# A change to a kernel

A Trainium2 kernel in Tile. Each change is traced through the code before it is run; then its result is given, and at the end why.

## The inputs

From the reference program:

~~~python
D_MODEL = 2048
BATCH = 1
SEQ = 128
DEPTH = 1
DEC_BATCH = 1
DEC_SEQ = 512
PAST_LEN = 256
GRID_W = 64
N_HEADS_A = 8
HEAD_K = 128
HEAD_V = 128
WIDTH_A = N_HEADS_A * HEAD_V
N_GROUPS_B = 8
GROUP_C = 128
WIDTH_B = N_GROUPS_B * GROUP_C
MIX_WIDTH = WIDTH_A + WIDTH_B
SGU_CHUNK = 128
DELTA_CHUNK = 64
SHORT_CONV = 5
FFN_CONV = 3
D_FF = 5632
N_MOD = 6
EPS = 1e-6
QK_WIDTH = N_HEADS_A * HEAD_K
QKV_WIDTH = 2 * QK_WIDTH + WIDTH_A
IN_OFFSETS = (QKV_WIDTH, QKV_WIDTH + WIDTH_A, QKV_WIDTH + WIDTH_A + 2 * N_HEADS_A,
              QKV_WIDTH + WIDTH_A + 4 * N_HEADS_A, QKV_WIDTH + WIDTH_A + 4 * N_HEADS_A + WIDTH_B)
P_IN = QKV_WIDTH + WIDTH_A + 4 * N_HEADS_A + 2 * WIDTH_B
kernel_name = "hybrid_gdn_gmlp_flow_step"
_first_inputs = setup_inputs
_narrow_inputs = setup_inputs
~~~

The reference program's inputs, by name, type and shape:

~~~text
x_prompt: float32 [1, 128, 2048]
x_sample: float32 [1, 512, 2048]
state_fwd: float32 [1, 1, 8, 128, 128]
state_bwd: float32 [1, 1, 8, 128, 128]
c: float32 [1, 2048]
c_ctx: float32 [2048]
w_ada: float32 [1, 2048, 12288]
b_ada: float32 [1, 12288]
norm1_w: float32 [1, 2048]
w_in: float32 [1, 2048, 6176]
conv_a_w: float32 [1, 1, 5, 3072]
a_log: float32 [1, 2, 8]
dt_bias: float32 [1, 2, 8]
gdn_norm_w: float32 [1, 128]
sgu_norm_w: float32 [1, 1024]
sgu_w: float32 [1, 8, 128, 128]
sgu_b: float32 [1, 8, 128]
w_out: float32 [1, 2048, 2048]
norm2_w: float32 [1, 2048]
w_up: float32 [1, 2048, 11264]
ffn_conv_w: float32 [1, 3, 3, 11264]
ffn_conv_b: float32 [1, 11264]
w_down: float32 [1, 5632, 2048]
final_norm_w: float32 [2048]
~~~

## The kernel

This version passes the check below. Parts that the changes do not touch are left out, as marked.

~~~python
from contextlib import ExitStack
import concourse.bass as bass
import concourse.tile as tile
from concourse import mybir
from concourse._compat import with_exitstack
F32 = mybir.dt.float32
F32R = mybir.dt.float32r
AF = mybir.ActivationFunctionType
ALU = mybir.AluOpType
PSUM = bass.MemoryType.PSUM
DRAM = bass.MemoryType.DRAM
D = 2048
KD = 16
TL, TC = 512, 128
T = TL + TC
HALF = 320
H = 8
NF = 44
EPS = 1e-6
CTX_OFF = 516
CONV_LEN = 644
ROWS, GW = 8, 64
NPAR = 5
LOG = False
PACK = (("ident", 128), ("b_ada", 6 * KD), ("n1w", KD), ("n2w", KD), ("fnw", KD), ("dmask", 256), ("a_log", 16),
        ("dt_bias", 16), ("i16", 16), ("rmask", 2), ("lv", 32), ("nl32", 32), ("i32", 32), ("conv_a", 120),
        ("gdn_w", 1), ("sgu_nw", 8))
class Light:
    def __init__(self, gen, deps=(), lat=0.0):
        self.gen, self.deps, self.lat = gen, deps, lat
        self.ready, self.done = None, None
class Weave:
    def __init__(self):
        self.t = 0.0
        self.lights = []
    def add(self, gen, deps=(), lat=0.0):
        x = Light(gen, deps, lat)
        self.lights.append(x)
        return x
    def _ready(self, x):
        if x.ready is None:
            if any(d.done is None for d in x.deps):
                return None
            x.ready = max([self.t if not x.deps else 0.0] + [d.done for d in x.deps]) + x.lat
        return x.ready
    def _advance(self, x):
        try:
            pe, lat = next(x.gen)
            self.t += pe
            x.ready = self.t + lat
        except StopIteration:
            x.done = self.t
            self.lights.remove(x)
    def poll(self):
        again = True
        while again:
            again = False
            for x in self.lights:
                r = self._ready(x)
                if r is not None and r <= self.t:
                    self._advance(x)
                    again = True
                    break
    def heavy(self, cost):
        self.t += cost
        self.poll()
    def finish(self, *xs):
        t0 = self.t
        while any(x.done is None for x in xs):
            rs = [(self._ready(x), n) for n, x in enumerate(self.lights)]
            r, n = min((r, n) for r, n in rs if r is not None)
            self.t = max(self.t, r)
            self._advance(self.lights[n])
        if LOG and self.t > t0 + 0.5:
            print(f"forced: {t0:.1f} -> {self.t:.1f}")
class Mark:
    def __init__(self, done=None):
        self.done = done
@with_exitstack
def hybrid_step_kernel(ctx: ExitStack, tc: tile.TileContext, i, o):
    nc = tc.nc
    V, S, G, PE, SY = nc.vector, nc.scalar, nc.gpsimd, nc.tensor, nc.sync
    ctx.enter_context(tc.manual_schedule())
    const = ctx.enter_context(tc.tile_pool(name="const", bufs=1))
    actp = ctx.enter_context(tc.tile_pool(name="act", bufs=16))
    wp = ctx.enter_context(tc.tile_pool(name="w", bufs=3))
    dram = ctx.enter_context(tc.tile_pool(name="dram", bufs=1, space=DRAM))
    psA = ctx.enter_context(tc.tile_pool(name="psA", bufs=2, space=PSUM))
    ps1 = ExitStack()
    psG = ps1.enter_context(tc.tile_pool(name="psG", bufs=3, space=PSUM))
    psB = ps1.enter_context(tc.tile_pool(name="psB", bufs=1, space=PSUM))
    wv = Weave()
    def gbank():
        return psG.tile([128, 512], F32, tag="g", name="g")
    def cload(name, shape):
        t = const.tile(shape, F32, name=name)
        SY.dma_start(out=t, in_=i[name])
        return t
    reqs = []
    def want(src, n):
        reqs.append((src, n))
    KP = 512
    for e in range(8):
        want(i["w_sv0"][e], KP)
        if e >= 3:
            want(i["w_h"][e - 3, 0], KP)
    for j in range(NPAR):
        want(i["w_h"][j, 1], KP)
    for m in range(NPAR, 32):
        for hf in range(2):
            want(i["w_h"][m, hf], KP)
    for ci in range(2):
        for pc in range(8):
            want(i["w_sv12"][ci, pc], 272)
    for nm, n in (("w_u", 8), ("w_out", KD)):
        for m in range(n):
            for hf in range(2):
                want(i[nm][m, hf], KP)
    for g in range(NF // 4):
        for n in range(4):
            for m in (2 * (4 * g + n), 2 * (4 * g + n) + 1):
                for hf in range(2):
                    want(i["w_up"][m, hf], KP)
            if n == 0 and g:
                for dp in range(8):
# ... lines 126 to 130 left out
    def load_to(r):
        while nxt["raw"] <= min(r, len(reqs) - 1):
            src, n = reqs[nxt["raw"]]
            raw = wp.tile([128, 1024], F32, tag="wraw", name="wraw")
            SY.dma_start(out=raw[:, :2 * n], in_=src)
            raws[nxt["raw"]] = raw
            nxt["raw"] += 1
    def conv_to(p):
        while nxt["conv"] <= min(p, 2 * len(reqs) - 1):
# ... lines 140 to 143 left out
            hi = wp.tile([128, KP], F32R, tag="whi", name="whi", bufs=4)
            lo = wp.tile([128, KP], F32R, tag="wlo", name="wlo", bufs=4)
# ... lines 146 to 150 left out
            nxt["conv"] += 1
    def piece():
        p = nxt["use"]
        nxt["use"] += 1
        conv_to(p + 2)
        load_to(p // 2 + 2)
        return pieces.pop(p)
    def new_act(k):
        return (actp.tile([128, T + 2], F32R, tag="ahi", name=f"ahi{k}"),
                actp.tile([128, T + 2], F32R, tag="alo", name=f"alo{k}"))
    def split(src, k):
        hi, lo = new_act(k)
        S.activation(out=hi[:, :T], in_=src, func=AF.Copy)
        V.tensor_tensor(out=lo[:, :T], in0=src, in1=hi[:, :T].bitcast(F32), op=ALU.subtract)
        return hi, lo
    def mm3(outs, wh, wl, xs, first, last, ext=0):
        for n, (a, b) in enumerate(((wl, xs[0]), (wh, xs[1]), (wh, xs[0]))):
            for hh in range(2):
                c = slice(hh * HALF, (hh + 1) * HALF + hh * ext)
                PE.matmul(out=outs[hh], lhsT=a, rhs=b[:, c], start=first and n == 0, stop=last and n == 2)
    def kprod(outs, acts, k0, k1, first, last, ext=0):
        for k in range(k0, k1):
            if k % 4 == 0:
                hi, lo = piece()
            c = slice(k % 4 * 128, (k % 4 + 1) * 128)
            mm3(outs, hi[:, c], lo[:, c], acts[k], first and k == k0, last and k == k1 - 1, ext)
            yield 0.82
    def pa_tile():
        pt = psA.tile([128, 2, 512], F32, tag="pA", name="pA")
        return pt, [pt[:, 0, :HALF], pt[:, 1, :HALF]]
    def proj(acts, k0=0, k1=KD, after=None):
        pt, outs = pa_tile()
        for k, c in enumerate(kprod(outs, acts, k0, k1, True, True), k0):
            wv.heavy(c)
            if after is not None:
                after(k)
        return pt
    c_pad = cload("c_pad", [128, KD, 32])
    S.activation(out=c_pad, in_=c_pad, func=AF.Silu)
    mods = const.tile([128, 6, KD, 2], F32, name="mods")
    scm = const.tile([128, 2, KD, 2], F32, name="scm")
    CH = [[(0, 2 * e), (0, 2 * e + 1), (1, 2 * e), (1, 2 * e + 1)] for e in range(8)]
# ... lines 193 to 197 left out
    cs = {}
    def ada_load_to(p, pool, last):
        while acur["n"] <= min(p, last):
            n = acur["n"]
            w = pool.tile([128, 2, 512], F32, tag="wada", name="wada")
            SY.dma_start(out=w, in_=i["w_ada"][n // 8, n % 8].rearrange("p (a b) -> p a b", a=2))
            aw[n] = w
            acur["n"] += 1
    def ada_piece(pa, ch, pc):
        w = aw.pop(ch * 8 + pc)
        for a in range(2):
            k = pc * 2 + a
            r = 32 * (k % 4)
            PE.matmul(out=pa[r:r + 32, :], lhsT=c_pad[:, k, :], rhs=w[:, a, :],
                      start=k < 4, stop=k >= 12, skip_group_check=True)
    def ada_finish(pa, ch, pool):
        asb = pool.tile([128, 512], F32, tag="asb", name="asb")
        S.activation(out=asb, in_=pa, func=AF.Copy)
        def rest():
# ... lines 217 to 220 left out
            am = pool.tile([128, 4, 2], F32, tag="am", name="am")
# ... lines 222 to 237 left out
    def ada_light(ch0, ch1, pool, spool, gap):
        for ch in range(ch0, ch1):
            pa = psB.tile([128, 512], F32, tag="pa", name="pa")
            for pc in range(8):
                ada_load_to(ch * 8 + pc + 1, pool, ch1 * 8 - 1)
                ada_piece(pa, ch, pc)
                yield 0.43, gap
            rest = ada_finish(pa, ch, spool)
            yield 0.0, 1.5
            rest()
            yield 0.43, gap
    def bcast_row(cols, get):
        a, b = get(), get()
        for c in range(5):
            PE.matmul(out=a[:, c * 128:(c + 1) * 128] if c < 4 else b[:, :128],
                      lhsT=cols[:, c:c + 1].to_broadcast([128, 128]), rhs=cs["ident"],
                      start=True, stop=True)
        return a, b
    def col_sums(acc, get):
        ps = get()
        for c in range(5):
            PE.matmul(out=ps[:, c:c + 1], lhsT=acc[:, c * 128:(c + 1) * 128], rhs=cs["ones"][:, 0:1],
                      start=True, stop=True)
        return ps
    def rsqrt5(ps, scale, eps, pool):
        r = pool.tile([128, 5], F32, tag="rs", name="rs")
        V.tensor_scalar(out=r, in0=ps[:, 0:5], scalar1=scale, scalar2=eps, op0=ALU.mult, op1=ALU.add)
        r2 = pool.tile([128, 5], F32, tag="rs2", name="rs2")
        G.tensor_tensor(out=r2, in0=r, in1=cs["mhalf"][:, 0:5], op=ALU.pow)
        return r2
    def sumsq(acc, src, first, pool, tag="sq"):
        if first:
            S.activation(out=acc, in_=src, func=AF.Square)
        else:
            sq = pool.tile([128, T], F32, tag=tag, name="sq")
            S.activation(out=sq, in_=src, func=AF.Square)
            V.tensor_tensor(out=acc, in0=acc, in1=sq, op=ALU.add)
    svss = const.tile([128, 5, 3], F32, name="svss")
    def sv_outs(n, get):
        a0, _ = pa_tile()
        a1, _ = pa_tile()
        g = get()
        return [a0[:, 0, :n], a0[:, 1, :n], a1[:, 0, :n], a1[:, 1, :n], g[:, :n]]
    def sv_k(outs, k, acts, wts, n):
        hi, lo = wts
        for t in range(5):
            tk = slice(t * 128, (t + 1) * 128)
            xh, xl = acts[k][0][:, tk], acts[k][1][:, tk]
            PE.matmul(out=outs[t], lhsT=xh, rhs=lo, start=k == 0, stop=False)
            PE.matmul(out=outs[t], lhsT=xh, rhs=hi, start=False, stop=False)
            PE.matmul(out=outs[t], lhsT=xl, rhs=hi, start=False, stop=k == KD - 1)
            yield 3 * n / 2400.0
    def sv_finish(outs, ci, col0, n, skip, get):
        for t in range(5):
            g = get()[:, :n]
            S.activation(out=g, in_=outs[t][:, skip:skip + n], func=AF.Gelu_apprx_tanh)
            G.dma_start(out=svd[:, t, col0:col0 + n], in_=g)
            S.activation(out=outs[t][:, skip:skip + n], in_=g, func=AF.Square, accum_out=svss[:, t, ci:ci + 1])
    mixd = dram.tile([KD, 128, T], F32, name="mixd")
    svd = dram.tile([128, 5, 1024], F32, name="svd")
    gcd = dram.tile([80, 128], F32, name="gcd")
    pard = dram.tile([NPAR, 128, 2, HALF], F32, name="pard")
    lbd = dram.tile([2, 128, 160], F32, name="lbd")
    abr = const.tile([128, 5, 32], F32, name="abr")
    hs = []
    with tc.tile_pool(name="start", bufs=1) as sp, tc.tile_pool(name="start2", bufs=2) as sp2, \
            tc.tile_pool(name="start7", bufs=6) as sp7:
        xs, xq = [], []
        for q in range(4):
            t = sp.tile([128, 4, T], F32, name=f"xq{q}")
            SY.dma_start(out=t, in_=i["xT"][:, q * 4:(q + 1) * 4, :])
            xq.append(t)
        pk = const.tile([128, sum(n for _, n in PACK)], F32, name="pk")
        SY.dma_start(out=pk, in_=i["pk"])
# ... lines 312 to 319 left out
        for nm, v, n in (("ones", 1.0, 128), ("half", 0.5, 8), ("mhalf", -0.5, 8)):
            cs[nm] = const.tile([128, n], F32, name=nm)
            V.memset(cs[nm], v)
        acc = sp.tile([128, T], F32, name="acc")
# ... lines 324 to 327 left out
        pa0 = psB.tile([128, 512], F32, tag="pa", name="pa")
        for pc in range(2):
# ... lines 330 to 333 left out
        bcs = sp.tile([128, T], F32, name="bcs")
        V.tensor_copy(out=bcs[:, :TL], in_=bc[0])
        V.tensor_copy(out=bcs[:, TL:], in_=bc[1][:, :TC])
        for k in range(2):
            V.tensor_tensor(out=xs[k], in0=xs[k], in1=bcs, op=ALU.mult)
        def modulate_k(k):
            x = xs[k]
            if k > 1:
                V.tensor_tensor(out=x, in0=x, in1=bcs, op=ALU.mult)
            for seg, r in ((slice(0, TL), 0), (slice(TL, T), 1)):
                V.tensor_scalar(out=x[:, seg], in0=x[:, seg], scalar1=scm[:, 0, k, r:r + 1],
                                scalar2=mods[:, 0, k, r:r + 1], op0=ALU.mult, op1=ALU.add)
            hs.append(split(x, k))
        pend = []
        outs = None
        def half_tile(j):
            pt, po = pa_half()
            for _ in kprod(po, hs, 0, 8, True, True):
                yield
            par = wp.tile([128, 1024], F32, tag="wraw", name="par")[:, 0:T].rearrange("p (a b) -> p a b", a=2)
            for hh in range(2):
                S.activation(out=par[:, hh, :], in_=pt[hh][:, :HALF], func=AF.Copy)
            G.dma_start(out=pard[j], in_=par)
        def pa_half():
            pt = [gbank(), gbank()]
            return pt, [p[:, :HALF] for p in pt]
        gq = []
        def g0():
            gq.append(0)
            return xq[3].rearrange("p a b -> p (a b)")[:, 480 * len(gq) - 480:480 * len(gq)]
        def sv_stage(e):
            for a in range(2):
                wts = piece()
                for _ in sv_k(outs, 2 * e + a, hs, wts, KP):
                    yield
            if e == 7:
                for t in range(5):
                    V.tensor_copy(out=abr[:, t, :], in_=outs[t][:, 0:32])
                sv_finish(outs, 0, 0, 480, 32, g0)
            if e >= 3:
                yield from half_tile(e - 3)
        def work(n):
            for _ in range(n):
                while pend:
                    if next(pend[0], 1) is None:
                        break
                    pend.pop(0)
        for e in range(8):
            pa = psB.tile([128, 512], F32, tag="pa", name="pa") if e else pa0
# ... lines 383 to 401 left out
    for nm in ("gc", "neg", "es", "egl", "beta"):
        gate[nm] = const.tile([128, 5, 2, H], F32, name=nm)
    dmask = cs["dmask"]
    def gates(gp):
        tri = hp.tile([128, 10, 128], F32, tag="DT", name="tri")[:, 0:4, :]
        G.dma_start(out=tri, in_=i["tri"])
        alog, dtb = cs["a_log"], cs["dt_bias"]
        yield 0.0, 0.0
        a = gp.tile([128, 5, 16], F32, name="a")
        V.tensor_tensor(out=a, in0=abr[:, :, 0:16], in1=dtb.unsqueeze(1).to_broadcast([128, 5, 16]),
                        op=ALU.add)
        e = gp.tile([128, 5, 16], F32, name="e")
        S.activation(out=e, in_=a, func=AF.Abs)
        S.activation(out=e, in_=e, func=AF.Exp, scale=-1.0)
        z = gp.tile([128, 5, 16], F32, name="z")
        V.tensor_scalar(out=z, in0=e, scalar1=2.0, scalar2=None, op0=ALU.add)
        V.reciprocal(out=z, in_=z)
        V.tensor_tensor(out=z, in0=z, in1=e, op=ALU.mult)
        z2 = gp.tile([128, 5, 16], F32, name="z2")
        V.tensor_tensor(out=z2, in0=z, in1=z, op=ALU.mult)
        p = gp.tile([128, 5, 16], F32, name="p")
        V.tensor_scalar(out=p, in0=z2, scalar1=1.0 / 17, scalar2=None, op0=ALU.mult)
        for n in (15, 13, 11, 9, 7, 5, 3):
            V.scalar_tensor_tensor(out=p, in0=p, scalar=1.0 / n, in1=z2, op0=ALU.add, op1=ALU.mult)
        V.scalar_tensor_tensor(out=p, in0=p, scalar=1.0, in1=z, op0=ALU.add, op1=ALU.mult)
        V.tensor_scalar(out=a, in0=a, scalar1=0.0, scalar2=None, op0=ALU.max)
        V.scalar_tensor_tensor(out=a, in0=p, scalar=2.0, in1=a, op0=ALU.mult, op1=ALU.add)
        S.activation(out=alog, in_=alog, func=AF.Exp)
        gl = gp.tile([128, 5, 2, H], F32, name="gl")
        V.scalar_tensor_tensor(out=gl.rearrange("p c d h -> p c (d h)"), in0=a, scalar=-1.0,
                               in1=alog.unsqueeze(1).to_broadcast([128, 5, 16]),
                               op0=ALU.mult, op1=ALU.mult)
        b = gate["beta"].rearrange("p c d h -> p c (d h)")
        S.activation(out=b, in_=abr[:, :, 16:32], func=AF.Exp, scale=-1.0)
        V.tensor_scalar(out=b, in0=b, scalar1=1.0, scalar2=None, op0=ALU.add)
        V.reciprocal(out=b, in_=b)
        yield 0.0, 9.0
        ps = gbank()
        pv = [ps[:, j * 80:(j + 1) * 80].rearrange("p (c d h) -> p c d h", c=5, d=2) for j in range(3)]
        for d in range(2):
            PE.matmul(out=pv[0][:, :, d, :], lhsT=tri[:, d, :], rhs=gl[:, :, d, :], start=True, stop=True)
            PE.matmul(out=pv[1][:, :, d, :], lhsT=tri[:, 2 + d, :], rhs=gl[:, :, d, :], start=True, stop=True)
        PE.matmul(out=pv[2], lhsT=cs["ones"], rhs=gl, start=True, stop=True)
        V.tensor_copy(out=gate["gc"], in_=pv[0])
        ghc = gp.tile([128, H, 5, 2], F32, name="ghc")
        for d in range(2):
            V.tensor_copy(out=ghc[:, :, :, d], in_=gate["gc"][:, :, d, :].rearrange("p c h -> p h c"))
        S.activation(out=gate["neg"], in_=pv[0], func=AF.Exp)
        V.tensor_scalar(out=gate["neg"], in0=gate["neg"], scalar1=-1.0, scalar2=None, op0=ALU.mult)
        S.activation(out=gate["es"], in_=pv[1], func=AF.Exp)
        S.activation(out=gate["egl"], in_=pv[2], func=AF.Exp)
        yield 1.1, 2.5
        pt = gbank()
        PE.transpose(out=pt[:80, :128], in_=ghc.rearrange("p h c d -> p (h c d)"), identity=cs["ident"])
        gr = hp.tile([128, 128], F32, tag="sqk", name="gr")[:80, :]
        V.tensor_copy(out=gr, in_=pt[:80, :128])
        G.dma_start(out=gcd, in_=gr)
        yield 0.1, 0.0
    hd = ExitStack()
    hp = hd.enter_context(tc.tile_pool(name="hd", bufs=1))
    hp2 = hd.enter_context(tc.tile_pool(name="hd2", bufs=2))
# ... lines 463 to 465 left out
    for n in range(2):
        pd = hp.tile([128, 648], F32, name=f"pad{n}")
        G.memset(pd, 0.0)
        pads.append(pd)
    UF = hp.tile([128, 10, 128], F32, name="UF")
    G.memset(UF, 0.0)
    T64 = hp.tile([128, 5, 64], F32, name="T64")
    G.memset(T64, 0.0)
    npad = [0]
    def off(c):
        return c * 128 if c < 4 else CTX_OFF
    def blk(b):
        return slice(32 * b, 32 * b + 32)
# ... lines 479 to 482 left out
    def load_part(j):
        t = wp.tile([128, 1024], F32, tag="wraw", name="part")[:, 0:T].rearrange("p (a b) -> p a b", a=2)
        SY.dma_start(out=t, in_=pard[j])
        return t
    def out_gate(pt, sg, j):
        src = pt[:, :, :HALF]
        if j < NPAR:
            part = load_part(j)
            yield 0.0, 3.0
            V.tensor_tensor(out=part, in0=src, in1=part, op=ALU.add)
            src = part
        S.activation(out=sg.rearrange("p (a b) -> p a b", a=2), in_=src, func=AF.Silu)
        yield 0.0, 0.0
    def conv(pt, idx, dst, j):
        part = None
        if j < NPAR:
# ... lines 499 to 507 left out
        yield 0.0, 1.0
        V.tensor_scalar(out=dst, in0=pd[:, 0:CONV_LEN], scalar1=cw[:, idx, 0:1], scalar2=None, op0=ALU.mult)
        for tp in range(1, 5):
            V.scalar_tensor_tensor(out=dst, in0=pd[:, tp:tp + CONV_LEN], scalar=cw[:, idx, tp:tp + 1],
                                   in1=dst, op0=ALU.mult, op1=ALU.add)
            yield 0.0, 0.8
        S.activation(out=dst, in_=dst, func=AF.Silu)
    dload = {}
    def delta_load(h):
        S0 = hp.tile([128, 2, 128], F32, tag="S0", name="S0")
        G.dma_start(out=S0, in_=i["states"][:, h].rearrange("d p e -> p d e"))
        R = hp.tile([128, 10, 128], F32, tag="R", name="R")
        G.dma_start(out=R, in_=gcd[10 * h:10 * h + 10, :].rearrange("u t -> (u t)").unsqueeze(0)
                    .to_broadcast([128, 1280]).rearrange("p (u t) -> p u t", u=10))
        dload[h] = (S0, R)
    def delta(h, KQ, Vt, sg, vfree, tails):
        gch, negh = gate["gc"][:, :, :, h], gate["neg"][:, :, :, h]
        esh, eglh, beh = gate["es"][:, :, :, h], gate["egl"][:, :, :, h], gate["beta"][:, :, :, h]
        S0, R = dload.pop(h)
        Kt = hp.tile([128, 5, 128], F32, tag="Kt", name="Kt")
        Vn = hp.tile([128, 5, 128], F32, tag="Vn", name="Vn")
        pk, pc = gbank(), gbank()
        for c in range(5):
            PE.transpose(out=pk[:, c * 128:(c + 1) * 128] if c < 4 else pc[:, 0:128],
                         in_=KQ[:, 0, off(c):off(c) + 128], identity=cs["ident"])
        V.tensor_copy(out=Kt[:, 0:4, :], in_=pk.rearrange("p (c t) -> p c t", c=4))
        V.tensor_copy(out=Kt[:, 4, :], in_=pc[:, 0:128])
        pv = gbank()
        ovs = [pv[:, c * 128:(c + 1) * 128] if c < 4 else pc[:, 128:256] for c in range(5)]
        for c in range(5):
            PE.transpose(out=ovs[c], in_=Vt[:, off(c):off(c) + 128], identity=cs["ident"])
        vfree.done = wv.t
        ssk = hp.tile([128, 5], F32, tag="ssk", name="ssk")
        sqk = hp.tile([128, 128], F32, tag="sqk", name="sqk")
        for c in range(5):
            S.activation(out=sqk, in_=Kt[:, c, :], func=AF.Square, accum_out=ssk[:, c:c + 1])
        DT = hp.tile([128, 10, 128], F32, tag="DT", name="DT")
        for c in range(5):
            for d in range(2):
                V.scalar_tensor_tensor(out=DT[:, 2 * c + d, :], in0=R[:, 2 * c + d, :],
                                       scalar=gch[:, c, d:d + 1], in1=dmask[:, d, :],
                                       op0=ALU.subtract, op1=ALU.add)
        S.activation(out=DT, in_=DT, func=AF.Exp)
        S.activation(out=R[:, 0:8, :], in_=R[:, 0:8, :], func=AF.Exp)
        V.tensor_scalar(out=ssk, in0=ssk, scalar1=EPS, scalar2=None, op0=ALU.add)
        nk = hp.tile([128, 5], F32, tag="nk", name="nk")
        G.tensor_tensor(out=nk, in0=ssk, in1=cs["half"][:, 0:5], op=ALU.pow)
        rk = hp.tile([128, 5], F32, tag="rk", name="rk")
        V.reciprocal(out=rk, in_=ssk)
        rb = hp.tile([128, 5, 2], F32, tag="rb", name="rb")
        V.tensor_tensor(out=rb, in0=beh, in1=rk.unsqueeze(2).to_broadcast([128, 5, 2]), op=ALU.mult)
        rbs = hp.tile([128, 5, 2], F32, tag="rbs", name="rbs")
        V.tensor_tensor(out=rbs, in0=rb, in1=esh, op=ALU.mult)
# ... lines 561 to 563 left out
        LT = hp.tile([128, 10, 128], F32, tag="LT", name="LT")
# ... lines 565 to 580 left out
        Ls = hp.tile([128, 10, 32], F32, tag="s1", name="Ls")
# ... lines 582 to 584 left out
        V.tensor_tensor(out=Ls, in0=Ls, in1=i32.unsqueeze(1).to_broadcast([128, 10, 32]), op=ALU.add)
        Ll = hp.tile([128, 10, 32], F32, tag="s3", name="Ll")
        V.transpose(out=Ll[:, 0::2, :], in_=Ls[:, 0::2, :])
        S.activation(out=Ll[:, 1::2, :], in_=Ls[:, 1::2, :], func=AF.Copy)
# ... lines 589 to 591 left out
        S.activation(out=KQ[:, 1, :], in_=KQ[:, 1, :], func=AF.Square)
        Lr = hp.tile([128, 10, 32], F32, tag="s2", name="Lr")
        V.transpose(out=Lr, in_=Ll)
# ... lines 595 to 598 left out
        scan = hp.tile([128, 20, 128], F32, tag="scan", name="scan")
# ... lines 600 to 605 left out
        W16 = hp.tile([128, 10, 16], F32, tag="W16", name="W16")
        tm = hp.tile([128, 10, 16], F32, tag="tm", name="tm")
        V.tensor_copy(out=W16, in_=i16.unsqueeze(1).to_broadcast([128, 10, 16]))
# ... lines 609 to 613 left out
        W = hp.tile([128, 10, 32], F32, tag="W", name="W")
        V.tensor_scalar(out=W[:, :, 0:16], in0=W16, scalar1=rmask[:, 0:1], scalar2=None, op0=ALU.mult)
        V.tensor_scalar(out=W[:, :, 16:32], in0=W16, scalar1=rmask[:, 1:2], scalar2=None, op0=ALU.mult)
        X = hp.tile([128, 10, 32], F32, tag="X", name="X")
        V.transpose(out=X, in_=W)
        yield 0.0, 1.0
        def quads(a, b):
            ps = gbank()
            p3 = ps[:, 0:320].rearrange("p (u t) -> p u t", u=10)
            for u in range(10):
                for q in range(4):
                    PE.matmul(out=p3[blk(q), u, :], lhsT=a[blk(q), u, :], rhs=b[blk(q), u, :],
                              start=True, stop=True)
            return p3
        p3 = quads(Lr, X)
        P = hp.tile([128, 10, 32], F32, tag="s1", name="P")
        V.tensor_tensor(out=P, in0=p3, in1=lv.unsqueeze(1).to_broadcast([128, 10, 32]), op=ALU.mult)
        yield 1.5, 0.9
        p3 = quads(W, P)
        Tt = hp.tile([128, 10, 32], F32, tag="s2", name="Tt")
        Uu = hp.tile([128, 10, 32], F32, tag="s3", name="Uu")
        V.tensor_tensor(out=Tt[:, 0::2, :], in0=X[:, 0::2, :], in1=p3[:, 0::2, :], op=ALU.add)
        V.tensor_tensor(out=Uu[:, 1::2, :], in0=X[:, 1::2, :], in1=p3[:, 1::2, :], op=ALU.add)
        V.transpose(out=Tt[:, 1::2, :], in_=Uu[:, 1::2, :])
        V.transpose(out=Uu[:, 0::2, :], in_=Tt[:, 0::2, :])
# ... lines 639 to 646 left out
        Q = hp.tile([128, 5, 32], F32, tag="Q", name="Q")
        V.tensor_copy(out=Q, in_=p3)
# ... lines 649 to 679 left out
        Q6 = hp.tile([128, 5, 64], F32, tag="Q6", name="Q6")
        V.tensor_copy(out=Q6, in_=p3)
        yield 1.1, 0.9
        p3 = gbank()[:, 0:320].rearrange("p (c t) -> p c t", c=5)
        for c in range(5):
            for d in range(2):
                lo, hi = halves[d], halves[1 - d]
                PE.matmul(out=p3[lo, c, :], lhsT=Q6[hi, c, :], rhs=UF[hi, 2 * c + d, hi],
                          start=True, stop=True)
        S.mul(out=UF[halves[0], 0::2, halves[1]], in_=p3[halves[0]], mul=-1.0)
        V.tensor_scalar(out=UF[halves[1], 1::2, halves[0]], in0=p3[halves[1]], scalar1=-1.0,
                        scalar2=None, op0=ALU.mult)
        yield 1.1, 0.5
        nst = hp.tile([128, 2, 128], F32, tag="nst", name="nst")
        sts = {0: S0[:, 0, :], 7: S0[:, 1, :]}
        for s in range(5):
            cd = [(s, 0), (3 - s, 1)] if s < 4 else [(4, 0), (4, 1)]
            pss, rr, vds = [], [], []
            for c, d in cd:
                ps = gbank()
                pss.append(ps)
                if s < 4:
                    PE.matmul(out=ps[:, 0:128], lhsT=KQ[:, 0, off(c):off(c) + 128], rhs=sts[2 * c + d],
                              start=True, stop=True)
                    r = hp.tile([128, 128], F32, tag=f"r{d}", name="r")
# ... lines 705 to 711 left out
            for n, (c, d) in enumerate(cd):
                PE.matmul(out=pss[n][:, 128:256], lhsT=UF[:, 2 * c + d, :], rhs=rr[n], start=True, stop=True)
                if s != 3:
                    vd = hp.tile([128, 128], F32, tag=f"vd{d}", name="vd")
# ... lines 716 to 733 left out
        G.dma_start(out=o["states"][:, h].rearrange("d p e -> p d e"), in_=nst)
        po, pc = gbank(), gbank()
        for c in range(5):
            oo = po[:, c * 128:(c + 1) * 128] if c < 4 else pc[:, 0:128]
            mms = [(scan[:, 8 + 2 * c + d, :], DT[:, 2 * c + d, :]) for d in range(2)]
            if c < 4:
                mms += [(sts[2 * c + d], R[:, 2 * c + d, :]) for d in range(2)]
            for n, (a, b) in enumerate(mms):
                PE.matmul(out=oo, lhsT=a, rhs=b, start=n == 0, stop=n == len(mms) - 1)
        if h + 1 < H:
            delta_load(h + 1)
        tails.append(wv.add(delta_tail(h, KQ, sg, scan, po, pc)))
        yield 3.9, 0.0
    def delta_tail(h, KQ, sg, scan, po, pc):
        y = scan[:, 0:5, :].rearrange("p a b -> p (a b)")
        for seg, pp in ((slice(0, TL), po), (slice(TL, T), pc[:, 0:TC])):
            S.activation(out=y[:, seg], in_=pp, func=AF.Square)
            V.scalar_tensor_tensor(out=sg[:, seg], in0=pp, scalar=gw, in1=sg[:, seg],
                                   op0=ALU.mult, op1=ALU.mult)
        for seg, o0 in ((slice(0, TL), 0), (slice(TL, T), CTX_OFF)):
            V.scalar_tensor_tensor(out=y[:, seg], in0=KQ[:, 1, o0:o0 + seg.stop - seg.start],
                                   scalar=128.0 * 128.0 * EPS, in1=y[:, seg], op0=ALU.mult, op1=ALU.add)
        yield 0.0, 2.6
        ps = col_sums(y, gbank)
        f = rsqrt5(ps, 1.0 / 128, 128.0 * EPS * EPS, hp)
        yield 1.1, 2.6
        b0, b1 = bcast_row(f, gbank)
        V.tensor_tensor(out=sg[:, :TL], in0=sg[:, :TL], in1=b0, op=ALU.mult)
        V.tensor_tensor(out=sg[:, TL:], in0=sg[:, TL:], in1=b1[:, :TC], op=ALU.mult)
        G.dma_start(out=mixd[h], in_=sg)
        yield 1.1, 0.0
    gpool = hd.enter_context(tc.tile_pool(name="gates", bufs=1))
    lg = wv.add(gates(gpool), [Mark(0.0)], 4.0)
    wv.poll()
    deltas, vfree, tails = [], [], []
    for h in range(H):
        if h > 1:
            wv.finish(deltas[h - 2])
            wv.finish(tails[h - 2])
        KQ = hp2.tile([128, 2, CONV_LEN], F32, tag="KQ", name="KQ")
        Vt = hp.tile([128, CONV_LEN], F32, tag="V", name="V")
        sg = hp2.tile([128, T], F32, tag="sg", name="sg")
        cl = []
        for j, dst in enumerate((KQ[:, 1, :], KQ[:, 0, :], Vt, None)):
# ... lines 778 to 783 left out
            else:
                cl.append(wv.add(out_gate(pt, sg, 4 * h + j)))
                wv.poll()
        deps = cl + [lg] + deltas[-1:]
        vfree.append(Mark())
        if h == 0:
            wv.finish(lg)
            delta_load(0)
        deltas.append(wv.add(delta(h, KQ, Vt, sg, vfree[-1], tails), deps, 0.3))
        if LOG:
            print(f"head {h} projected at {wv.t:.1f}", [d.done and round(d.done) for d in deltas])
    def g1():
        return hp2.tile([128, 272], F32, tag="svt", name="svt")
    for ci in (1, 2):
        outs = sv_outs(272, gbank)
        for k in range(KD):
            wts = piece()
            for c in sv_k(outs, k, hs, wts, 272):
                wv.heavy(c)
        sv_finish(outs, ci, 480 + 272 * (ci - 1), 272, 0, g1)
    rsv = hp.tile([128, 5], F32, name="rsv")
    def sv_norm():
        yield 0.0, 3.0
        rs = hp.tile([128, 5], F32, name="rs_sv")
        V.tensor_reduce(out=rs, in_=svss, axis=mybir.AxisListType.X, op=ALU.add)
        V.tensor_scalar(out=rs, in0=rs, scalar1=1.0 / 1024, scalar2=EPS, op0=ALU.mult, op1=ALU.add)
        G.tensor_tensor(out=rsv, in0=rs, in1=cs["mhalf"][:, 0:5], op=ALU.pow)
        yield 0.0, 1.5
    ln = wv.add(sv_norm())
    def sgu(g, pt):
        ug = hp2.tile([128, T], F32, tag="sg", name="ug")
        S.activation(out=ug.rearrange("p (a b) -> p a b", a=2), in_=pt[:, :, :HALF], func=AF.Gelu_apprx_tanh)
        sv = hp.tile([128, CONV_LEN], F32, tag="V", name="sv")[:, 0:T].rearrange("p (t c) -> p t c", t=5)
        SY.dma_start(out=sv, in_=svd[:, :, g * 128:(g + 1) * 128])
        wb = hp2.tile([128, 2, 128], F32, tag="sgwb", name="sgwb")
        SY.dma_start(out=wb, in_=i["sgu_wb"][:, g])
        yield 0.0, 4.0
        V.tensor_tensor(out=sv, in0=sv, in1=rsv.unsqueeze(2).to_broadcast([128, 5, 128]), op=ALU.mult)
        yield 0.0, 1.0
        pa, pb = gbank(), gbank()
        for t in range(5):
            PE.matmul(out=pa[:, t * 128:(t + 1) * 128] if t < 4 else pb[:, 0:128],
                      lhsT=sv[:, t, :], rhs=wb[:, 0, :], start=True, stop=True)
        mt = holds[8 + g].rearrange("p (t i) -> p t i", t=5)
        V.scalar_tensor_tensor(out=mt[:, 0:4, :], in0=pa.rearrange("p (t i) -> p t i", t=4),
                               scalar=snw[:, g:g + 1],
                               in1=wb[:, 1, :].unsqueeze(1).to_broadcast([128, 4, 128]),
                               op0=ALU.mult, op1=ALU.add)
        V.scalar_tensor_tensor(out=mt[:, 4, :], in0=pb[:, 0:128], scalar=snw[:, g:g + 1],
                               in1=wb[:, 1, :], op0=ALU.mult, op1=ALU.add)
        V.tensor_tensor(out=holds[8 + g], in0=holds[8 + g], in1=ug, op=ALU.mult)
        yield 1.1, 0.0
    holds = []
    def mix_load():
        for pool, tag, n in ((hp2, "KQ", 2), (hp2, "KQ", 2), (hp, "scan", 4), (hp, "LT", 2), (hp, "DT", 2),
                             (hp, "R", 2), (hp, "Kt", 1), (hp, "Vn", 1)):
            if tag == "KQ":
                t = pool.tile([128, 2, CONV_LEN], F32, tag=tag, name="mixh")[:, :, 0:T]
            else:
                t = pool.tile([128, 5 * n, 128], F32, tag=tag, name="mixh")
                t = t.rearrange("p (a b) c -> p a (b c)", a=n)
            holds.extend(t[:, a, :] for a in range(n))
        for k in range(8):
            (SY if k < 6 else G).dma_start(out=holds[k], in_=mixd[k])
        yield 0.0, 0.0
    ms = []
    def mix_split(k):
        if k < 14:
            ms.append(split(holds[k], k))
    sgs = []
    lm = wv.add(mix_load(), deltas + tails)
    for g in range(8):
        pt = proj(hs, after=mix_split if g == 7 else None)
        sgs.append(wv.add(sgu(g, pt), [ln, lm] + sgs[-1:]))
        wv.poll()
    wv.finish(sgs[6])
    ms.append(split(holds[14], 14))
    wv.finish(la, *deltas, *tails)
    def mix_last(k):
        if k == 14:
            wv.finish(sgs[7])
            ms.append(split(holds[15], 15))
    pt0 = proj(ms, after=mix_last)
    hd.close()
    x1p = ctx.enter_context(tc.tile_pool(name="x1", bufs=1))
    fp = ctx.enter_context(tc.tile_pool(name="ff", bufs=1))
    fp2 = ctx.enter_context(tc.tile_pool(name="ff2", bufs=2))
    x1, h2 = [], []
    fcw = fp.tile([128, 2 * NF, 9], F32, name="fcw")
    SY.dma_start(out=fcw, in_=i["ffn_w"])
    fcb = fp.tile([128, 2 * NF], F32, name="fcb")
    SY.dma_start(out=fcb, in_=i["ffn_b"])
    NP = (ROWS + 2) * (GW + 2)
    fpads = []
    for n in range(2):
        pd = fp.tile([128, NP + TC + 2], F32, name=f"fpad{n}")
        G.memset(pd, 0.0)
        fpads.append(pd)
    def residual(pt, k, m):
        x = x1[k]
        for seg, hh, b, r in ((slice(0, HALF), 0, slice(0, HALF), 0),
                              (slice(HALF, TL), 1, slice(0, TL - HALF), 0),
                              (slice(TL, T), 1, slice(TL - HALF, HALF), 1)):
            V.scalar_tensor_tensor(out=x[:, seg], in0=pt[:, hh, b], scalar=mods[:, m, k, r:r + 1],
                                   in1=x[:, seg], op0=ALU.mult, op1=ALU.add)
    def h2_split(k):
        hi, lo = new_act(k)
        for seg, r in ((slice(0, TL), 0), (slice(TL, T), 1)):
            sc = scm[:, 1, k, r:r + 1]
            S.activation(out=hi[:, seg], in_=x1[k][:, seg], func=AF.Copy, scale=sc)
            V.scalar_tensor_tensor(out=lo[:, seg], in0=x1[k][:, seg], scalar=sc,
                                   in1=hi[:, seg].bitcast(F32), op0=ALU.mult, op1=ALU.subtract)
        V.tensor_copy(out=hi[:, T:], in_=mods[:, 3, k, :])
        V.tensor_tensor(out=lo[:, T:], in0=mods[:, 3, k, :], in1=hi[:, T:].bitcast(F32), op=ALU.subtract)
        h2.append((hi, lo))
    with tc.tile_pool(name="ada2", bufs=2) as ap2, tc.tile_pool(name="ada1", bufs=1) as ap1:
        la = wv.add(ada_light(20, 24, ap2, ap1, 4.4))
        acc = fp.tile([128, T], F32, tag="bcs", name="acc")
        for k in range(KD):
            x = x1p.tile([128, T], F32, name=f"x1_{k}")
# ... lines 904 to 917 left out
    def norm2():
        yield 0.0, 10.0
        r2 = rsqrt5(col_sums(acc, gbank), 1.0 / D, EPS, fp)
        yield 0.6, 2.6
        bc = bcast_row(r2, gbank)
        bcs = fp.tile([128, T], F32, tag="bcs", name="bcs")
        S.activation(out=bcs[:, :TL], in_=bc[0], func=AF.Copy)
        S.activation(out=bcs[:, TL:], in_=bc[1][:, :TC], func=AF.Copy)
        bcss.append(bcs)
        yield 1.1, 0.0
    ln2 = wv.add(norm2())
    with tc.tile_pool(name="gg", bufs=5) as ggp:
        def up(m, tag):
            pt, _ = pa_tile()
            for c in kprod([pt[:, 0, :HALF], pt[:, 1, :HALF + 2]], h2, 0, KD, True, True, 2):
                wv.heavy(c)
            acc = fp2.tile([128, T], F32, tag=tag, name=tag)
            return acc, wv.add(upconv(m, pt, acc), [ln2])
        def upconv(m, pt, acc):
# ... lines 937 to 940 left out
            wsh = fp2.tile([128, 2], F32, tag="wsh", name="wsh")
# ... lines 942 to 971 left out
        def gate_mul(gt, vl, hi, lo):
            S.activation(out=gt, in_=gt, func=AF.Silu)
            yield 0.0, 0.8
            V.tensor_tensor(out=vl, in0=gt, in1=vl, op=ALU.mult)
            S.activation(out=hi, in_=vl, func=AF.Copy)
            yield 0.0, 0.8
            V.tensor_tensor(out=lo, in0=vl, in1=hi.bitcast(F32), op=ALU.subtract)
        def gated(n):
            gt, l1 = up(2 * n, "gt")
            vl, l2 = up(2 * n + 1, "vl")
            hi = ggp.tile([128, T], F32R, tag="ghi", name="ghi")
            lo = ggp.tile([128, T], F32R, tag="glo", name="glo")
            return (hi, lo), wv.add(gate_mul(gt, vl, hi, lo), [l1, l2], 0.0)
        def down(g, gs, ls):
            def part(d, q0, q1):
                (hi, lo), pt = ws[d], pts[d]
                for q in range(q0, q1):
                    c = slice(q * 128, (q + 1) * 128)
                    mm3([pt[:, 0, :HALF], pt[:, 1, :HALF]], hi[:, c], lo[:, c], gs[q], q == 0, q == 3)
                    wv.heavy(0.82)
# ... lines 992 to 994 left out
            for d in range(KD):
                if d not in ws:
                    for e in range(d, max(d + 1, early)):
                        ws[e] = piece()
                        pts[e] = psD.tile([128, 2, 512], F32, tag="d", name="d")
# ... lines 1000 to 1008 left out
        for g in range(NF // 4):
            cur = []
            for n in range(4):
                cur.append(gated(4 * g + n))
                if g == 0 and n == 0:
                    wv.finish(ln2)
                    ps1.close()
                    psD = ctx.enter_context(tc.tile_pool(name="psD", bufs=2, space=PSUM))
# ... lines 1017 to 1020 left out
        facc = fp.tile([128, T], F32, tag="bcs", name="facc")
        fnw = cs["fnw"]
        down(NF // 4 - 1, [x[0] for x in prev], [x[1] for x in prev])
        pt, _ = pa_tile()
        r2 = rsqrt5(col_sums(facc, lambda: pt[:, 0, :]), 1.0 / D, EPS, fp)
        pt, _ = pa_tile()
        bc = bcast_row(r2, iter([pt[:, 0, :], pt[:, 1, :]]).__next__)
        bcs = fp.tile([128, T], F32, tag="bcs", name="rf")
        S.activation(out=bcs[:, :TL], in_=bc[0], func=AF.Copy)
        V.tensor_copy(out=bcs[:, TL:], in_=bc[1][:, :TC])
# ... lines 1031 to 1033 left out
OUTS = {"y": (128, KD, T), "states": (2, H, 128, 128)}
def layout(**x):
# ... lines 1036 to 1038 left out
    A = {}
# ... lines 1040 to 1056 left out
    def tiles(w):
        n = w.shape[1] // 128
        return w.reshape(2, 8, 128, n, 128).transpose(3, 0, 2, 1, 4).reshape(n, 2, 128, 1024)
    A["w_h"] = tiles(w[:, :4096]).reshape(4, 8, 2, 128, 1024).transpose(1, 0, 2, 3, 4).reshape(32, 2, 128, 1024)
    A["w_u"] = tiles(w[:, 4128:5152])
    def rows(w):
        return w.reshape(8, 2, 128, w.shape[1]).transpose(0, 2, 1, 3).reshape(8, 128, -1)
    sv = w[:, 5152:]
# ... lines 1065 to 1097 left out
def kernel(**inputs):
# ... lines 1099 to 1103 left out
    ins = {k: nc.dram_tensor(f"in_{k}", v.shape, F32, kind="ExternalInput").ap() for k, v in arrays.items()}
    outs = {k: nc.dram_tensor(f"out_{k}", s, F32, kind="ExternalOutput").ap() for k, s in OUTS.items()}
# ... lines 1106 to 1112 left out
~~~

## The check

Each version is built for the chip and then run in the instruction-level simulator with its race detector on. The run must end, and the outputs must be finite and agree with the reference within bounds. A version can fail by a data race, a semaphore race, a deadlock, NaN or inf, wrong values, a read of memory that it has not written, or a refusal by the build. The simulator fills memory that was never written with NaN and refuses most reads of bytes that still belong to an earlier tile. Tile gives a tile its slot at its first write; tiles of one tag take their slots in the order in which the code first writes them, while other ready work may be reordered; a deadlock over slots is found when the kernel is built.

## Change 1, to the kernel above

~~~diff
--- before.py
+++ after.py
@@ -21,6 +21,7 @@
 CONV_LEN = 644
 ROWS, GW = 8, 64
 NPAR = 5
+SVAT = (1, 3, 5)
 LOG = False
 PACK = (("ident", 128), ("b_ada", 6 * KD), ("n1w", KD), ("n2w", KD), ("fnw", KD), ("dmask", 256), ("a_log", 16),
         ("dt_bias", 16), ("i16", 16), ("rmask", 2), ("lv", 32), ("nl32", 32), ("i32", 32), ("conv_a", 120),
@@ -109,9 +110,11 @@
     for m in range(NPAR, 32):
         for hf in range(2):
             want(i["w_h"][m, hf], KP)
-    for ci in range(2):
-        for pc in range(8):
-            want(i["w_sv12"][ci, pc], 272)
+        if m % 4 == 3 and m // 4 in SVAT:
+            u = SVAT.index(m // 4)
+            for pc in range(8):
+                for ci in ((u,) if u < 2 else (0, 1)):
+                    want(i["w_sv12"][ci, pc], 272)
     for nm, n in (("w_u", 8), ("w_out", KD)):
         for m in range(n):
             for hf in range(2):
@@ -273,6 +276,7 @@
             S.activation(out=sq, in_=src, func=AF.Square)
             V.tensor_tensor(out=acc, in0=acc, in1=sq, op=ALU.add)
     svss = const.tile([128, 5, 3], F32, name="svss")
+    rsv = const.tile([128, 5], F32, name="rsv")
     def sv_outs(n, get):
         a0, _ = pa_tile()
         a1, _ = pa_tile()
@@ -514,16 +518,16 @@
         S.activation(out=dst, in_=dst, func=AF.Silu)
     dload = {}
     def delta_load(h):
-        S0 = hp.tile([128, 2, 128], F32, tag="S0", name="S0")
+        S0 = hp.tile([128, 2, 128], F32, tag="S0", name="S0", bufs=2)
         G.dma_start(out=S0, in_=i["states"][:, h].rearrange("d p e -> p d e"))
-        R = hp.tile([128, 10, 128], F32, tag="R", name="R")
+        R = hp.tile([128, 10, 128], F32, tag="LT", name="Rr")
         G.dma_start(out=R, in_=gcd[10 * h:10 * h + 10, :].rearrange("u t -> (u t)").unsqueeze(0)
                     .to_broadcast([128, 1280]).rearrange("p (u t) -> p u t", u=10))
         dload[h] = (S0, R)
     def delta(h, KQ, Vt, sg, vfree, tails):
         gch, negh = gate["gc"][:, :, :, h], gate["neg"][:, :, :, h]
         esh, eglh, beh = gate["es"][:, :, :, h], gate["egl"][:, :, :, h], gate["beta"][:, :, :, h]
-        S0, R = dload.pop(h)
+        S0, Rr = dload.pop(h)
         Kt = hp.tile([128, 5, 128], F32, tag="Kt", name="Kt")
         Vn = hp.tile([128, 5, 128], F32, tag="Vn", name="Vn")
         pk, pc = gbank(), gbank()
@@ -544,11 +548,12 @@
         DT = hp.tile([128, 10, 128], F32, tag="DT", name="DT")
         for c in range(5):
             for d in range(2):
-                V.scalar_tensor_tensor(out=DT[:, 2 * c + d, :], in0=R[:, 2 * c + d, :],
+                V.scalar_tensor_tensor(out=DT[:, 2 * c + d, :], in0=Rr[:, 2 * c + d, :],
                                        scalar=gch[:, c, d:d + 1], in1=dmask[:, d, :],
                                        op0=ALU.subtract, op1=ALU.add)
         S.activation(out=DT, in_=DT, func=AF.Exp)
-        S.activation(out=R[:, 0:8, :], in_=R[:, 0:8, :], func=AF.Exp)
+        R = hp.tile([128, 8, 128], F32, tag="R", name="R")
+        S.activation(out=R, in_=Rr[:, 0:8, :], func=AF.Exp)
         V.tensor_scalar(out=ssk, in0=ssk, scalar1=EPS, scalar2=None, op0=ALU.add)
         nk = hp.tile([128, 5], F32, tag="nk", name="nk")
         G.tensor_tensor(out=nk, in0=ssk, in1=cs["half"][:, 0:5], op=ALU.pow)
@@ -690,6 +695,8 @@
         V.tensor_scalar(out=UF[halves[1], 1::2, halves[0]], in0=p3[halves[1]], scalar1=-1.0,
                         scalar2=None, op0=ALU.mult)
         yield 1.1, 0.5
+        if h + 1 < H:
+            delta_load(h + 1)
         nst = hp.tile([128, 2, 128], F32, tag="nst", name="nst")
         sts = {0: S0[:, 0, :], 7: S0[:, 1, :]}
         for s in range(5):
@@ -740,8 +747,6 @@
                 mms += [(sts[2 * c + d], R[:, 2 * c + d, :]) for d in range(2)]
             for n, (a, b) in enumerate(mms):
                 PE.matmul(out=oo, lhsT=a, rhs=b, start=n == 0, stop=n == len(mms) - 1)
-        if h + 1 < H:
-            delta_load(h + 1)
         tails.append(wv.add(delta_tail(h, KQ, sg, scan, po, pc)))
         yield 3.9, 0.0
     def delta_tail(h, KQ, sg, scan, po, pc):
@@ -762,6 +767,44 @@
         V.tensor_tensor(out=sg[:, TL:], in0=sg[:, TL:], in1=b1[:, :TC], op=ALU.mult)
         G.dma_start(out=mixd[h], in_=sg)
         yield 1.1, 0.0
+    def sv_unit(u):
+        if u < 2:
+            a0, a1 = pa_tile()[0], pa_tile()[0]
+            outs = [a0[:, 0, :272], a0[:, 1, :272], a1[:, 0, :272], a1[:, 1, :272]]
+            jobs = [(k, (u,), range(4)) for k in range(KD)]
+        else:
+            a0 = pa_tile()[0]
+            outs = [a0[:, 0, :272], a0[:, 1, :272]]
+            jobs = [(2 * pc + a, (ci,), (4,)) for pc in range(8) for ci in range(2) for a in range(2)]
+        for k, (ci,), ts in jobs:
+            hi, lo = piece()
+            for t in ts:
+                out = outs[t] if u < 2 else outs[ci]
+                xh, xl = (x[:, t * 128:(t + 1) * 128] for x in hs[k])
+                PE.matmul(out=out, lhsT=xh, rhs=lo, start=k == 0, stop=False)
+                PE.matmul(out=out, lhsT=xh, rhs=hi, start=False, stop=False)
+                PE.matmul(out=out, lhsT=xl, rhs=hi, start=False, stop=k == KD - 1)
+                wv.heavy(0.345)
+        gs = []
+        for n in range(0, len(outs), 2):
+            g = wp.tile([128, 1024], F32, tag="wraw", name="svg")[:, 0:544].rearrange("p (a b) -> p a b", a=2)
+            for a in range(2):
+                S.activation(out=g[:, a, :], in_=outs[n + a], func=AF.Gelu_apprx_tanh)
+            dst = svd[:, n:n + 2, 480 + 272 * u:752 + 272 * u] if u < 2 else \
+                svd[:, 4, 480:1024].rearrange("p (a b) -> p a b", a=2)
+            G.dma_start(out=dst, in_=g)
+            gs += [g[:, 0, :], g[:, 1, :]]
+        junk = gbank()[:, :272]
+        for n, g in enumerate(gs):
+            t, ci = (n, 1 + u) if u < 2 else (4, 1 + n)
+            S.activation(out=junk, in_=g, func=AF.Square, accum_out=svss[:, t, ci:ci + 1])
+    def sv_norm():
+        yield 0.0, 3.0
+        rs = hp.tile([128, 5], F32, name="rs_sv")
+        V.tensor_reduce(out=rs, in_=svss, axis=mybir.AxisListType.X, op=ALU.add)
+        V.tensor_scalar(out=rs, in0=rs, scalar1=1.0 / 1024, scalar2=EPS, op0=ALU.mult, op1=ALU.add)
+        G.tensor_tensor(out=rsv, in0=rs, in1=cs["mhalf"][:, 0:5], op=ALU.pow)
+        yield 0.0, 1.5
     gpool = hd.enter_context(tc.tile_pool(name="gates", bufs=1))
     lg = wv.add(gates(gpool), [Mark(0.0)], 4.0)
     wv.poll()
@@ -792,28 +835,14 @@
         deltas.append(wv.add(delta(h, KQ, Vt, sg, vfree[-1], tails), deps, 0.3))
         if LOG:
             print(f"head {h} projected at {wv.t:.1f}", [d.done and round(d.done) for d in deltas])
-    def g1():
-        return hp2.tile([128, 272], F32, tag="svt", name="svt")
-    for ci in (1, 2):
-        outs = sv_outs(272, gbank)
-        for k in range(KD):
-            wts = piece()
-            for c in sv_k(outs, k, hs, wts, 272):
-                wv.heavy(c)
-        sv_finish(outs, ci, 480 + 272 * (ci - 1), 272, 0, g1)
-    rsv = hp.tile([128, 5], F32, name="rsv")
-    def sv_norm():
-        yield 0.0, 3.0
-        rs = hp.tile([128, 5], F32, name="rs_sv")
-        V.tensor_reduce(out=rs, in_=svss, axis=mybir.AxisListType.X, op=ALU.add)
-        V.tensor_scalar(out=rs, in0=rs, scalar1=1.0 / 1024, scalar2=EPS, op0=ALU.mult, op1=ALU.add)
-        G.tensor_tensor(out=rsv, in0=rs, in1=cs["mhalf"][:, 0:5], op=ALU.pow)
-        yield 0.0, 1.5
-    ln = wv.add(sv_norm())
+        if h in SVAT:
+            sv_unit(SVAT.index(h))
+        if h == SVAT[2]:
+            ln = wv.add(sv_norm())
     def sgu(g, pt):
-        ug = hp2.tile([128, T], F32, tag="sg", name="ug")
+        ug = hp.tile([128, CONV_LEN], F32, tag="V", name="ug")[:, 0:T]
         S.activation(out=ug.rearrange("p (a b) -> p a b", a=2), in_=pt[:, :, :HALF], func=AF.Gelu_apprx_tanh)
-        sv = hp.tile([128, CONV_LEN], F32, tag="V", name="sv")[:, 0:T].rearrange("p (t c) -> p t c", t=5)
+        sv = wp.tile([128, 1024], F32, tag="wraw", name="sv")[:, 0:T].rearrange("p (t c) -> p t c", t=5)
         SY.dma_start(out=sv, in_=svd[:, :, g * 128:(g + 1) * 128])
         wb = hp2.tile([128, 2, 128], F32, tag="sgwb", name="sgwb")
         SY.dma_start(out=wb, in_=i["sgu_wb"][:, g])
@@ -824,37 +853,53 @@
         for t in range(5):
             PE.matmul(out=pa[:, t * 128:(t + 1) * 128] if t < 4 else pb[:, 0:128],
                       lhsT=sv[:, t, :], rhs=wb[:, 0, :], start=True, stop=True)
-        mt = holds[8 + g].rearrange("p (t i) -> p t i", t=5)
+        mf = early[g % 2] if g < EARLY else holds[8 + g]
+        mt = mf.rearrange("p (t i) -> p t i", t=5)
         V.scalar_tensor_tensor(out=mt[:, 0:4, :], in0=pa.rearrange("p (t i) -> p t i", t=4),
                                scalar=snw[:, g:g + 1],
                                in1=wb[:, 1, :].unsqueeze(1).to_broadcast([128, 4, 128]),
                                op0=ALU.mult, op1=ALU.add)
         V.scalar_tensor_tensor(out=mt[:, 4, :], in0=pb[:, 0:128], scalar=snw[:, g:g + 1],
                                in1=wb[:, 1, :], op0=ALU.mult, op1=ALU.add)
-        V.tensor_tensor(out=holds[8 + g], in0=holds[8 + g], in1=ug, op=ALU.mult)
+        V.tensor_tensor(out=mf, in0=mf, in1=ug, op=ALU.mult)
+        if g < EARLY:
+            G.dma_start(out=mixd[8 + g], in_=mf)
         yield 1.1, 0.0
-    holds = []
+    EARLY = 5
+    early, holds, ms, sgs = [], [], [], []
+    def early_alloc():
+        t = hp2.tile([128, 2, CONV_LEN], F32, tag="KQ", name="mixe")
+        early.extend(t[:, a, 0:T] for a in range(2))
+        yield 0.0, 0.0
     def mix_load():
-        for pool, tag, n in ((hp2, "KQ", 2), (hp2, "KQ", 2), (hp, "scan", 4), (hp, "LT", 2), (hp, "DT", 2),
-                             (hp, "R", 2), (hp, "Kt", 1), (hp, "Vn", 1)):
-            if tag == "KQ":
-                t = pool.tile([128, 2, CONV_LEN], F32, tag=tag, name="mixh")[:, :, 0:T]
-            else:
-                t = pool.tile([128, 5 * n, 128], F32, tag=tag, name="mixh")
-                t = t.rearrange("p (a b) c -> p a (b c)", a=n)
-            holds.extend(t[:, a, :] for a in range(n))
+        for t in (hp.tile([128, 20, 128], F32, tag="scan", name="mixh"), hp.tile([128, 10, 128], F32, tag="LT", name="mixh"),
+                  hp.tile([128, 10, 128], F32, tag="DT", name="mixh"), UF):
+            t = t.rearrange("p a b -> p (a b)").rearrange("p (a b) -> p a b", b=T)
+            holds.extend(t[:, a, :] for a in range(t.shape[1]))
+        t = hp2.tile([128, 2, CONV_LEN], F32, tag="KQ", name="mixh")
+        holds.extend(t[:, a, 0:T] for a in range(2))
+        holds.append(hp.tile([128, 5, 128], F32, tag="Kt", name="mixh").rearrange("p a b -> p (a b)"))
+        holds.extend(early)
+        holds.append(hp.tile([128, 5, 128], F32, tag="Vn", name="mixh").rearrange("p a b -> p (a b)"))
         for k in range(8):
             (SY if k < 6 else G).dma_start(out=holds[k], in_=mixd[k])
         yield 0.0, 0.0
-    ms = []
+    def mix_load2():
+        for k in range(8, 8 + EARLY):
+            (SY if k < 7 + EARLY else G).dma_start(out=holds[k], in_=mixd[k])
+        yield 0.0, 0.0
     def mix_split(k):
         if k < 14:
             ms.append(split(holds[k], k))
-    sgs = []
     lm = wv.add(mix_load(), deltas + tails)
+    le = wv.add(early_alloc(), [deltas[6], tails[6]])
     for g in range(8):
+        if g == 7:
+            wv.finish(lm, lm2)
         pt = proj(hs, after=mix_split if g == 7 else None)
-        sgs.append(wv.add(sgu(g, pt), [ln, lm] + sgs[-1:]))
+        sgs.append(wv.add(sgu(g, pt), [ln, le] + vfree[-1:] + ([lm] if g >= EARLY else []) + sgs[-1:]))
+        if g == EARLY - 1:
+            lm2 = wv.add(mix_load2(), [lm, sgs[-1]])
         wv.poll()
     wv.finish(sgs[6])
     ms.append(split(holds[14], 14))
~~~

### Trace

1. Hunks in order.
- `SVAT = (1, 3, 5)`; the `w_sv12` requests move behind w_h m = 7, 15, 23.
- `rsv` goes to `const`.
- `S0` gets bufs=2; the raw gate rows become `Rr` under tag "LT"; `R` becomes [128,8,128] under tag "R".
- `delta_load(h + 1)` moves ahead of the scan loop.
- New `sv_unit` (psA tiles, "wraw" tiles, one psG bank, `svd`, `svss`); `sv_norm` moves up.
- The block of two sv passes after the head loop is removed.
- `sgu`: `ug` on tag "V", `sv` on tag "wraw", results in `early` or `holds`.
- `early_alloc`, the new `mix_load`, `mix_load2`, and changed dependencies in the last loop.

2. Do requests and pieces agree? For u=0 the requests are pc = 0..7 of ci 0, two pieces each, and the jobs are k = 0..15. For u=2 the requests go pc, then ci, and the jobs go pc, ci, a: the first pieces are (k0,ci0), (k1,ci0), (k0,ci1), (k1,ci1). Head 1 consumes m = 4..7, and the sv requests follow m = 7. The orders match.

3. Outputs of `sv_unit`. Units 0 and 1 fill t = 0..3 of columns 480:752 and 752:1024. Unit 2 fills t = 4, 480:1024, viewed as 2 x 272. `svss` receives ci 1 and 2 for every t, and ci 0 came from `sv_finish(outs, 0, ...)`. Each accumulation region is a 272-column slice of its own bank, with start at k=0 and stop at k=15. All bytes of `svd` and `svss` have writers.

4. "wraw", 3 slots. After a unit's last piece p = 2r+1, `conv_to(p + 2)` has used up request r+1 and `load_to` has r+2 loaded. One raw is live, so two svg tiles fit. For `sv` in `sgu`: after piece p=2r the live raws are r+1 and r+2. At p=2r+2, r+1 is converted before r+3 is loaded. Two raws plus one `sv` make three, and the `sgs[-1:]` dependency allows one `sv` at a time. The interior of `conv_to` is left out; this count uses its loop header.

5. Tag "LT". `Rr` is read by the DT loop and by `S.activation(out=R, in_=Rr[:, 0:8, :]...)`, both before `LT` is created. The final products index `R` only for c < 4, so up to 7. `delta_load(h + 1)` is issued after the last printed UF block product; the printed tail of `delta` never names `LT`, though some of its lines are left out. `S0` of h+1 has a second slot. Sizes: S0 +1024 bytes, R -1024, svt -2176; the pool shrinks. Nothing fails here on the printed lines.

6. The mix tiles. scan gives 4 holds, LT 2, DT 2, UF 2, KQ 2, Kt 1, early 2, Vn 1: sixteen. `holds[0..3]` lie in scan, `holds[6]` and `holds[7]` in DT. `early` becomes holds[13] and [14], while the early DRAM results 8..12 go to UF, KQ and Kt. No overlap.

7. What does `lm` wait for? `lm = wv.add(mix_load(), deltas + tails)` builds a new list at that moment. An entry enters `tails` only at the end of `delta(h)`: `tails.append(wv.add(delta_tail(...)))`. In the old code the removed sv block stood between head 7 and this line: 2 x 16 x 5 x 0.34 = 54 units of `wv.heavy`, time in which delta 7 and its tail could be emitted. Now nothing advances `wv` between adding delta 7 and adding `lm`. Delta 7 has not even started, so `tails[7]` cannot be in the list. (`tails[6]` must exist for `le`; head 7's projections give at least 4 x 16 x 0.82 = 52 units for that, plausible but not provable here.)

8. Does another rule put tail 7 before `mix_load` anyway? Trace `poll`. Delta 7's last trip adds tail 7 to the end of `lights`, then `yield 3.9, 0.0` makes it ready at the new t. The scan restarts. Delta 7 stands before `lm` and ends with `x.done = self.t`. The scan restarts again. `lm` now has all listed deps done, and its ready is that same t. It stands before tail 7 in `lights`, so `mix_load` is emitted first. Under `finish`, `min((r, n)...)` resolves the tie by index the same way. The inversion does not depend on the yields left out.

9. Consequence for slots. `mix_load` makes a new tile of tag "scan" (bufs=1) and its SY DMAs write holds[0..3]. The old scan tile is still wanted: `y = scan[:, 0:5, :]...` is written by tail 7 and read by `col_sums(y, gbank)`, both emitted afterwards. The new tile's first write waits for a release that belongs to later code. If order is kept as written under `tc.manual_schedule()`, that wait never ends and the build reports it. If only each engine's own order counts, S, V and PE may still pass: the next pieces were converted ahead, and `col_sums` comes 2.6 units later. So this cycle alone rests on how strict the manual order is.

10. Consequence for banks. psG has three, and `po` and `pc` stay live until tail 7's first segment. The `sgu` lights also stand before tail 7 in `lights`, and time has just jumped by 3.9. An `sgu` third segment becoming ready in that window runs first: `pa, pb = gbank(), gbank()` wants two banks with one free. `pb` waits for `po` or `pc`. Their readers include tail 7's V operations, queued behind the sgu operation on V that reads `pb`. The Trainium skill's PSUM page describes the VectorE queue as strict FIFO, so this would be a second cycle. It depends on timing.

11. Consequence for data. `holds[7]` is read by G from `mixd[7]`, but tail 7's `G.dma_start(out=mixd[h], in_=sg)` is emitted later. A build that got through would read DRAM bytes without a writer. No reordering helps, since the read comes first in the code.

12. Remaining places. `ug` on "V" waits for `vfree[-1:]`, and the prior `ug` ends with the previous sgu. `early` takes KQ(6)'s slot behind `deltas[6], tails[6]`. `mix_load2` follows lm and sgu 4. These close.

13. Forecast. The certain fault is the missing `tails[7]` in `lm`'s dependencies. It shows first while slots are handed out: scan's new tile waits on a tail emitted later, with the bank cycle beside it, so a deadlock at build is the most likely form. Should the scheduler slip past, the unwritten `mixd[7]` gives an invalid read or NaN. A pass would require tail 7 to precede `mix_load`, which step 8 excludes.

Verdict before the run: it deadlocks (chance of passing: 5 in 100).

### Result

The version produced NaN or inf.

~~~text
NonfiniteError: mixd_84 has 81920 nan elements, 100%
~~~

## Trying a fix

Steps 7, 8 and 11 found this: the 81920 NaN elements of mixd_84 are 128 x 640, one slice, hence `mixd[7]`, read before tail 7 writes it. `lm` needs a completion mark that exists before tail 7 does; `tlast` supplies it without forcing earlier projection work.

~~~diff
--- before.py
+++ after.py
@@ -518,4 +518,5 @@
         S.activation(out=dst, in_=dst, func=AF.Silu)
     dload = {}
+    tlast = Mark()
     def delta_load(h):
         S0 = hp.tile([128, 2, 128], F32, tag="S0", name="S0", bufs=2)
@@ -767,4 +768,6 @@
         V.tensor_tensor(out=sg[:, TL:], in0=sg[:, TL:], in1=b1[:, :TC], op=ALU.mult)
         G.dma_start(out=mixd[h], in_=sg)
+        if h == H - 1:
+            tlast.done = wv.t
         yield 1.1, 0.0
     def sv_unit(u):
@@ -892,5 +895,5 @@
         if k < 14:
             ms.append(split(holds[k], k))
-    lm = wv.add(mix_load(), deltas + tails)
+    lm = wv.add(mix_load(), deltas + tails + [tlast])
     le = wv.add(early_alloc(), [deltas[6], tails[6]])
     for g in range(8):
~~~

`mix_load` is now emitted after the write of `mixd[7]` and after the last uses of scan and KQ, so the read finds data. `lm` comes a few units later, yet `wv.finish(lm, lm2)` still precedes the splits, and sgu 5 has about 11 units before `holds[13]` is split. Emission up to tail 7 keeps its order, so the bank cycle of step 10 gains no new opening. The remaining risk is slot timing in later sgu work. Chance of passing: 85 in 100.

The patched version passed the check.

The run confirms that holding `lm` back until tail 7 stores `mixd[7]` is enough here; it was not run on a chip. This cures the fault and gives up loading the mix tiles before that store; `mix_load2` and the `sgu` lights from g = 5 on, which depend on `lm`, wait with it. The slab size alone does not name `mixd[7]`; the emission order does. "Emission up to tail 7 keeps its order" is false for `mix_load`, which moves behind it. `[deltas[6], tails[6]]` still indexes a list filled during the weave.

## Why change 1 failed

Tile tracks dependencies in the order in which the code emits accesses, so a load emitted before its store has no writer to wait for; the check's rule then supplies NaN. In the earlier passing kernel the removed sv passes gave time in which tail 7 likely joined `tails`. A chip would be harmed: the load is issued before the store, so head 7's mix input would be whatever DRAM held (not run).

The trace in hindsight. Step 13 went wrong in its ranking. It calls a deadlock "the most likely form", although step 9 had said its cycle "rests on how strict the manual order is" and step 10 that its own "depends on timing". Step 11 needed only a build that got through.

The queue check was missing. `holds[6]` and `holds[7]` lie in the DT tile, whose delta 7 readers were already emitted, so G's two loads do not wait for the tail. The scan loads wait on SY, while the tail runs on S, V, PE and G. Step 9 saw that S, V and PE could pass but did not follow G, which carries both the read of `mixd[7]` and its later store.

The build produced a program, so neither cycle stopped it. The patched version makes `lm` wait for tail 7's store, which removes step 9's inversion. The early `sgu` lights do not depend on `tlast`, so nothing in their dependencies excludes step 10's interleaving, and the patched version passed.

To carry over. When a dependency list is built from a list that generators fill as they run, check what it holds at that moment, above all after a change removes or moves work ahead of it. If a DRAM load can then be emitted before its store, follow the queue it is issued on before ranking a slot deadlock above the unwritten read.
